# A change to a kernel

A Trainium2 kernel in raw Bass. Each change is traced through the code before it is run; then its result is given, and at the end why.

## The inputs

From the reference program:

~~~python
D_MODEL = 1024
BATCH = 1
SEQ = 256
DEPTH = 2
GRID_W = 64
CTX_LEN = 256
N_MIXERS = 3
Q_BLOCK = 128
ROPE_THETA = 10000.0
NORM_EPS = 1e-6
N_MOD = 6
MLA_HEADS = 8
MLA_Q_LORA = 512
MLA_KV_LORA = 256
MLA_NOPE = 128
MLA_ROPE = 64
MLA_V = 128
CONV_WIDTH = 3
CONV_DIM = D_MODEL
GQA_HEADS = 16
GQA_KV_HEADS = 8
GQA_HEAD_DIM = 128
MOE_GROUPS = 4
MOE_EXPERTS_PER_GROUP = 8
MOE_EXPERTS = MOE_GROUPS * MOE_EXPERTS_PER_GROUP
MOE_TOP_K = 2
MOE_FF = 512
MOE_BLOCK = 128
HEAD_DIM = 64
ATTN_Q_HEADS = D_MODEL // (2 * HEAD_DIM)
ATTN_KV_HEADS = max(1, ATTN_Q_HEADS // 4)
RET_HEADS = D_MODEL // (2 * HEAD_DIM)
ATTN_WIDTH = ATTN_Q_HEADS * HEAD_DIM
KV_WIDTH = ATTN_KV_HEADS * HEAD_DIM
RET_WIDTH = RET_HEADS * HEAD_DIM
MIX_WIDTH = ATTN_WIDTH + RET_WIDTH
IN_WIDTH = ATTN_WIDTH + 2 * KV_WIDTH + 4 * RET_WIDTH
WINDOW = 128
ATTN_BLOCK = 128
RET_CHUNK = 128
RET_THETA = 10000.0
D_FF = ((8 * D_MODEL // 3 + 127) // 128) * 128
LN_EPS = 1e-5
GN_EPS = 1e-6
def setup_inputs(seed=0):
    out = dict(first_inputs(seed))
    for name, value in second_inputs(seed + 1).items():
        if name != "x":
            out[name + "_2"] = value
    return out
def setup_inputs(seed=0):
    import zlib
    import numpy as np
    out = dict(_drawn_inputs(seed))
    spreads = {}
    factors = {'mla_g_q': 8.0,
     'mla_g_kv': 6.688,
     'moe_b_group': 12.473,
     'attn_sinks_2': 37.618,
     'norm_ffn_g': 3.768,
     'moe_b_expert': 6.032}
    for name, (base, spread) in spreads.items():
        noise = np.random.default_rng([zlib.crc32(name.encode()), seed]).standard_normal(out[name].shape)
        drawn = base * np.exp(spread * noise) if base else spread * noise
        out[name] = __import__('jax').numpy.asarray(drawn.astype(out[name].dtype))
    for name, factor in factors.items():
        out[name] = (out[name] * factor).astype(out[name].dtype)
    return out
~~~

## The kernel

This version passes the check below. Parts that the changes do not touch are left out, as marked.

~~~python
from contextlib import ExitStack
import concourse.bass as bass
import numpy as np
from concourse import mybir
F32 = mybir.dt.float32
F32R = mybir.dt.float32r
I32 = mybir.dt.int32
BF16 = mybir.dt.bfloat16
ACT = mybir.ActivationFunctionType
ALU = mybir.AluOpType
X = mybir.AxisListType.X
P = 128
# ... lines 13 to 30 left out
D_FF = 2816
FFT = D_FF // P
HD = 64
AH, AKV, RH = 8, 2, 8
ALPHA = (2 * LAYERS) ** 0.25
LN_EPS, GN_EPS = 1e-5, 1e-6
MASKED = -1e30
RING = 6
SLOT = 4096
RING_2 = 4
EXTRA = 4
AHEAD = 4
A_PLACE = RING + EXTRA
SPARE_PLACE = A_PLACE + 1
RING_2_ORDER = (1, 3, 2, 0)
SCRATCH = 256
UNIT = 1024
# ... lines 48 to 54 stand in the diff
    return EXPERTS + 2 * tokens // (CAP + 1) + 2
def shape_constants():
    f = np.float32
    ident = np.eye(P, dtype=f)
    ones = np.ones((P, P), f)
    before = np.triu(np.ones((P, P), f), 1)
    iota = np.tile(np.arange(P, dtype=f), (P, 1))
    lane = np.arange(P)[:, None] + P * np.arange(4)[None, :]
    place = np.concatenate([2 * lane + 1, 2 * lane + 2, lane + 1], axis=1).astype(f)
    half = (np.arange(P)[:, None] // CAP - 2).astype(f)
    base = np.concatenate([ident, ones, before, iota, place, half], axis=1)
    def angles(pos, half, theta):
        freq = theta ** (-np.arange(half, dtype=f) / f(half))
        return (pos.astype(f)[:, None] * freq[None, :].astype(f)).astype(f)
    rows, cols = np.repeat(np.arange(TL // GRID_W), GRID_W), np.tile(np.arange(GRID_W), TL // GRID_W)
    quarter = ROPE // 4
    ang = np.concatenate([angles(p, quarter, f(10000.0)).T for p in (rows, rows, cols, cols)], axis=0)
# ... lines 72 to 93 left out
            turn_r[b + 2 * i, b + 2 * i + 1] = 1.0
    head_mean = np.kron(np.eye(2, dtype=f), np.full((HD, HD), 1.0 / HD, f))
    q, k = np.arange(P)[:, None], np.arange(P)[None, :]
    own = np.where(q >= k, 0.0, MASKED).astype(f)
    prev = np.where(q - k + P < P, 0.0, MASKED).astype(f)
    mask = np.concatenate([own, prev, own], axis=1)
    log_gamma = np.log1p(-np.exp2(-5.0 - np.arange(RH, dtype=f))).astype(f)
    diff = np.arange(TL, dtype=f)[None, :] - np.arange(P, dtype=f)[:, None]
    decay = [np.where(diff >= 0, np.exp(np.maximum(diff, 0.0) * g), 0.0).astype(f) for g in log_gamma]
    mix = np.concatenate([np.cos(a), np.sin(a), np.cos(r), np.sin(r), turn_a, turn_r, head_mean, mask,
                          ones / f(D)] + decay, axis=1).astype(f)
    return base, mla, mix
VEC = {}
VEC_WIDTH = 0
for _name, _width in (("cond", 2 * KD), ("b_mod", 2 * 48), ("norm_mix", 2 * KD), ("norm_ffn", 2 * KD),
                      ("final", KD), ("g_q", 4), ("g_kv", 2), ("conv", 3 * KD), ("ln", LAYERS * 6 * KD),
                      ("router", 2 * KD * 36), ("router_bias", 2 * 36), ("sinks", LAYERS * AH)):
# ... lines 111 to 118 stand in the diff
    made = []
    def __init__(self, sem, base=0, per_turn=0):
        self.sem, self.base, self.n, self.per_turn = sem, base, base, per_turn
        Signal.made.append(self)
class Lane:
    def __init__(self, eng, line, spare):
        self.eng, self.line, self.spare, self.turn, self.last = eng, line, spare, None, None
    def wait(self, signal, value):
        value += signal.base
        if self.turn is not None and signal.per_turn:
            value = self.turn * signal.per_turn + value
        self.eng.wait_ge(signal.sem, value)
    def inc(self, ins, signal=None):
        signal = signal or self.line
        ins.then_inc(signal.sem, 1)
        signal.n += 1
        self.last = (signal, signal.n - signal.base)
# ... lines 136 to 141 left out
def program(nc, xT, vec, base_c, mla_c, mix_c, cond_c, w, out):
    ctx = ExitStack()
    with ctx:
# ... lines 145 to 177 left out
        ps = ctx.enter_context(nc.psum_tensor("ps", [P, 8, 512], F32))
# ... lines 179 to 202 left out
        loop_line = {"act": sig("loop_line_act", ACT_PER_LAYER), "dve": sig("loop_line_dve", DVE_PER_LAYER)}
        loads, frees, arrivals, place_of, before = [], [], [], [], []
# ... lines 205 to 214 left out
        def plan(src, shape, freed_by, at=None):
            n = len(loads)
            if at is None:
# ... lines 218 to 241 left out
        def slot_ready(L, n, later=0):
# ... lines 243 to 245 left out
        def begin(L, name):
            s = counters[name]
            if s:
                value = 3 * s
                if L.turn is not None:
# ... lines 251 to 270 left out
        class Opening:
            SLOTS = 4
            def __init__(self):
# ... lines 274 to 280 left out
                self.var = shared("norm_var", 1)
# ... lines 282 to 322 left out
            def act(self, L):
# ... lines 324 to 335 left out
                L.eng.wait_ge(self.var.sem, 1)
# ... lines 337 to 345 left out
            def dve(self, L):
# ... lines 347 to 353 left out
                L.inc(v.tensor_scalar(RS[:, 0, :], ps[:, 6, :], 1.0 / D, NORM_EPS, ALU.mult, ALU.add), self.var)
# ... lines 355 to 368 left out
        def stream_weights(L, weights, bank, signal, half_in=None):
# ... lines 370 to 420 left out
        WEIGHT_SUMS = SPARE[:, KD * (TL + 4):KD * (TL + 4) + 2 * RAW_UNITS].rearrange("p (u a) -> p u a", a=2)
# ... lines 422 to 424 left out
        def raw_columns(L, gain, bias):
            cols = RAW_HIGH[:, :, TL:TL + 4]
            L.inc(L.eng.tensor_scalar(cols[:, :, 0], gain, -1.0, None, ALU.mult))
            L.inc(L.eng.tensor_scalar(cols[:, :, 2], gain if bias is None else bias, 0.0 if bias is None else 1.0, None, ALU.mult))
# ... lines 429 to 431 left out
            if bias is None:
# ... lines 433 to 441 left out
        def raw_products(L, stage, u, bank):
            L.wait(stage.w_split, u + 1)
            wh, wl = stage.parts(u)
            for k in range(KD):
                if u == 0:
                    L.wait(stage.raw_split, k + 1)
# ... lines 448 to 450 left out
            L.inc(mm, stage.w_used)
        def correct_raw(L, stage, u, bank, o, signal=None):
            stage.units_used(L, u + 1)
# ... lines 454 to 459 left out
        class EarlyLayerNorm:
            FIRST = 4
            def __init__(self, i):
# ... lines 463 to 472 left out
                self.var = shared("norm_var", 1, 3)
# ... lines 474 to 476 left out
                self.raw = raw_stream(3, 1) if i == 2 else raw_stream(1, 1)
# ... lines 478 to 481 left out
            def own_tiles(self, L):
                return () if not self.raw or self.goes_on(L) else (KD - 1,)
# ... lines 484 to 498 left out
            def act_raw(self, L, k):
                if self.raw and self.goes_on(L):
                    L.wait(self.centred, k + 1)
                    keep_raw_high(L, LN_OFF[:, k, :], self.gain(k), k, self.raw)
            def dve_raw(self, L, k):
                if self.raw and self.goes_on(L):
                    keep_raw_low(L, LN_OFF[:, k, :], self.gain(k), k, self.raw)
# ... lines 506 to 511 left out
            def act(self, L):
                load_table(L, ACT.Sqrt)
                self.act_square(L, KD - 1)
                self.act_raw(L, KD - 1)
                L.wait(self.mean, 1)
                L.inc(L.eng.activation(LN_MEAN_SQ, ps[:, 6, 0:TL], ACT.Square), self.kept)
                L.inc(L.eng.copy(LN_MEAN, ps[:, 6, 0:TL]), self.kept)
                L.wait(self.var, 1)
                L.inc(L.eng.activation(RS[:, 0, 0:TL], RS[:, 0, 0:TL], ACT.Sqrt), self.std)
                stage, later = self.next
                on = self.goes_on(L)
                if on:
                    stage.round_weights(L, UNITS - 1, later)
                    if self.raw:
                        stage.round_weights(L, UNITS, later)
                for k in range(KD):
                    L.wait(self.scaled, k + 1)
                    L.inc(L.eng.activation(XT[:, k, 0:TL], XT[:, k, 0:TL], ACT.Identity,
# ... lines 530 to 539 stand in the diff
                    L.join()
                    other = XT[:, 0, 0:TL] if k == 1 else LN_SUM
                    L.inc(L.eng.tensor_tensor(LN_SUM, other, XT[:, k, 0:TL], ALU.add), self.ready if k == self.FIRST - 1 else None)
            def dve_centre(self, L, k):
                L.wait(self.kept, 1)
                L.inc(L.eng.tensor_tensor(LN_OFF[:, k, :], XT[:, k, 0:TL], LN_CENTRE, ALU.subtract), self.centred)
            def dve_sum(self, L, k):
                L.join()
                other = LN_OFF[:, self.FIRST, :] if k == self.FIRST + 1 else LN_SUM
                L.inc(L.eng.tensor_tensor(LN_SUM, other, LN_OFF[:, k, :], ALU.add), self.ready if k == KD - 2 else None)
            def dve_sum_square(self, L, k):
                L.wait(self.squares, k + 1)
                L.join()
                other = LN_SQ[:, 0, :] if k == 1 else LN_SQUARES
                L.inc(L.eng.tensor_tensor(LN_SQUARES, other, LN_SQ[:, k, :], ALU.add), self.ready if k == KD - 2 else None)
            def dve(self, L):
                for k in (KD - 2, KD - 1):
# ... lines 557 to 559 left out
                L.inc(L.eng.scalar_tensor_tensor(out=RS[:, 0, 0:TL], in0=ps[:, 7, 0:TL], scalar=LN_EPS / ALPHA ** 2, in1=LN_MEAN_SQ,
                                                 op0=ALU.add, op1=ALU.subtract), self.var)
                own = self.own_tiles(L)
                for k in own:
                    L.wait(self.kept, 3)
                    L.inc(L.eng.tensor_tensor(LN_OFF[:, k, :], LN_OFF[:, k, :], LN_MEAN, ALU.subtract))
                L.wait(self.std, 1)
                L.inc(L.eng.reciprocal(RS[:, 0, 0:TL], RS[:, 0, 0:TL]))
                L.join()
                stage, later = self.next
                on = self.goes_on(L)
                if self.raw and on:
                    stage.split_weights(L, UNITS - 1, later)
                for k in range(KD):
                    if k not in own:
                        L.wait(self.less_mean, k + 1)
                    L.inc(L.eng.scalar_tensor_tensor(out=XT[:, k, 0:TL], in0=LN_OFF[:, k, :],
                                                     scalar=LNP[:, 2 * self.i * KD + k:2 * self.i * KD + k + 1],
                                                     in1=RS[:, 0, 0:TL], op0=ALU.mult, op1=ALU.mult), self.scaled)
                    if k >= 2 and on:
# ... lines 580 to 590 stand in the diff
                if self.raw and self.goes_on(L):
                    L.wait(self.raw[1], KD)
                for k in range(KD):
                    if k in self.own_tiles(L):
                        continue
                    d = LN_OFF[:, k, :]
                    L.inc(L.eng.tensor_tensor(d, d, LN_MEAN, ALU.subtract), self.less_mean)
        x_high, x_split = sig("x_high"), sig("x_split")
        def stream_split(use, per_turn):
            return [Signal(s.sem, KD * use, 3 * KD * per_turn) for s in (x_high, x_split)]
        def stream_high(L, made, k, signals):
            L.wait(made, k + 1)
            L.inc(L.eng.copy(XS[:, 0, k, :], XT[:, k, 0:TL]), signals[0])
        def stream_low(L, k, signals):
            L.wait(signals[0], k + 1)
            L.inc(L.eng.tensor_tensor(XS[:, 1, k, :], XT[:, k, 0:TL], high(XS[:, 0, k, :]), ALU.subtract), signals[1])
        ROUTER_SHIFT = RS[:, 0, 0:KD * 36].rearrange("p (k n) -> p k n", k=KD)
# ... lines 608 to 610 left out
        class TokenNorm:
            def __init__(self, l):
# ... lines 613 to 616 left out
                self.var = shared("norm_var", 1)
# ... lines 618 to 678 left out
            def act(self, L):
                load_table(L, ACT.Sqrt)
                begin(L, "act")
                L.wait(self.var, 1)
                L.inc(L.eng.activation(TOKEN_ROOT, TOKEN_ROOT, ACT.Sqrt), self.std)
                end(L, "act")
            def dve(self, L):
                begin(L, "dve")
                L.wait(self.sums, 2)
                L.inc(L.eng.tensor_scalar(TOKEN_ROOT, ps[:, 5, 0:4].rearrange("p (t a) -> p t a", a=2)[:, :, 0], 1.0 / D, NORM_EPS,
                                          ALU.mult, ALU.add), self.var)
# ... lines 690 to 694 left out
        class Norm:
            def __init__(self, name, l, which, tokens):
                self.l, self.which, self.T = l, which, tokens
                plain = which == 2
                self.raw = raw_stream(0, 0)
# ... lines 700 to 702 left out
                self.var = shared("norm_var", 1)
# ... lines 704 to 717 left out
            def act_raw(self, L, k):
                keep_raw_high(L, XT[:, k, 0:TL], vcol("final", KD)[:, k:k + 1], k, self.raw)
            def dve_raw(self, L, k):
                keep_raw_low(L, XT[:, k, 0:TL], vcol("final", KD)[:, k:k + 1], k, self.raw)
            BUSY = {2: 4}
            def pe(self, L):
                if self is norms[4]:
                    self.before_sums = 3 * counters["pe"]
                    counters["pe"] += 1
                    return
                begin(L, "pe")
                keep_busy(L, self.BUSY.get(norms.index(self), 0), 7)
                end(L, "pe")
            def act(self, L):
                load_table(L, ACT.Sqrt)
                begin(L, "act")
                T = self.T
                if self is norms[4]:
                    for u in range(2, UNITS + 1):
                        ffns[0].round_weights(L, u)
                L.wait(self.var, 1)
                L.inc(L.eng.activation(RS[:, 0, 0:T], RS[:, 0, 0:T], ACT.Sqrt), self.std)
                if self is norms[2]:
                    for k in range(KD):
                        L.wait(self.scaled, k + 1)
# ... lines 743 to 751 stand in the diff
                T = self.T
                if self is norms[4]:
                    L.inc(L.eng.memset(LN_MEAN, 0.0))
                    for u in range(2, UNITS):
                        ffns[0].split_weights(L, u)
                L.wait(self.sums, 1)
                L.inc(L.eng.tensor_scalar(RS[:, 0, 0:T], ps[:, self.bank, 0:T], 1.0 / D, NORM_EPS, ALU.mult, ALU.add), self.var)
                if self is norms[4]:
                    ffns[0].split_weights(L, UNITS)
                if self is norms[2]:
                    conv.split_weights(L, 1)
                L.wait(self.std, 1)
                L.inc(L.eng.reciprocal(RS[:, 0, 0:T], RS[:, 0, 0:T]))
                L.join()
                for k in range(KD):
                    if self is norms[2]:
                        L.inc(L.eng.scalar_tensor_tensor(out=A[:, k, 0:T], in0=XT[:, k, 0:T], scalar=GAIN[self.l][:, self.which, k, 0:1],
                                                         in1=RS[:, 0, 0:T], op0=ALU.mult, op1=ALU.mult), self.scaled)
                    else:
                        L.inc(L.eng.scalar_tensor_tensor(out=XT[:, k, 0:T], in0=XT[:, k, 0:T],
                                                         scalar=vcol("final", KD)[:, k:k + 1], in1=RS[:, 0, 0:T],
# ... lines 773 to 778 stand in the diff
                        L.inc(L.eng.scalar_tensor_tensor(out=CONV_XS[:, 1, k, :], in0=A[:, k, 0:T], scalar=self.shift(k),
                                                         in1=high(CONV_XS[:, 0, k, :]), op0=ALU.add, op1=ALU.subtract), conv.x_split)
                    conv.split_weights(L, CONV_AHEAD)
# ... lines 782 to 793 stand in the diff
                self.mean = shared("ln_mean", 1, 3)
                self.centred = shared("ln_centred", KD, 3)
                self.squares = shared("norm_sq_act", KD, 3)
                self.sums = shared("norm_sums", 1, 3)
                self.var = shared("norm_var", 1, 3)
                self.std = shared("norm_std", 1, 3)
                self.scaled = shared("norm_scaled", KD, 3)
                self.done = shared("norm_done", KD, 3)
            def mean_tile(self, L, added, k, value=None):
                if k == 0:
                    L.eng.wait_ge(mix_in.sem, 32)
                L.wait(added, value or k + 1)
                mm = L.eng.matmul(ps[:, self.banks[0], 0:TL], MEAN, XT[:, k, 0:TL], start=k == 0, stop=k == KD - 1)
                if k == KD - 1:
                    L.inc(mm, self.mean)
            def pe_sums(self, L):
                for k in range(KD):
                    L.wait(self.squares, k + 1)
                    mm = L.eng.matmul(ps[:, self.banks[1], 0:TL], MEAN, LN_TILES[:, k, TL:TA], start=k == 0, stop=k == KD - 1)
                L.inc(mm, self.sums)
            def pe(self, L):
                end(L, "pe")
            def gain(self, k):
                return LNP[:, 2 * self.i * KD + k:2 * self.i * KD + k + 1]
            def act_raw(self, L, k):
                keep_raw_high(L, XT[:, k, 0:TL], self.gain(k), k, self.raw)
            def dve_raw(self, L, k):
                keep_raw_low(L, XT[:, k, 0:TL], self.gain(k), k, self.raw)
            def act(self, L):
                load_table(L, ACT.Sqrt)
                L.wait(self.mean, 1)
                L.inc(L.eng.copy(LN_MEAN, ps[:, self.banks[0], 0:TL]), self.mean_kept)
                for k in range(KD):
# ... lines 827 to 833 stand in the diff
                    L.wait(self.scaled, k + 1)
                    L.inc(L.eng.activation(XT[:, k, 0:TL], XT[:, k, 0:TL], ACT.Identity,
                                           bias=LNP[:, (2 * self.i + 1) * KD + k:(2 * self.i + 1) * KD + k + 1]), self.done)
# ... lines 837 to 854 stand in the diff
                for k in range(KD):
                    L.inc(L.eng.scalar_tensor_tensor(out=XT[:, k, 0:TL], in0=LN_TILES[:, k, 0:TL],
                                                     scalar=LNP[:, 2 * self.i * KD + k:2 * self.i * KD + k + 1],
                                                     in1=RS[:, 0, 0:TL], op0=ALU.mult, op1=ALU.mult), self.scaled)
                    if k >= 2:
# ... lines 860 to 866 stand in the diff
        COND_ROW = take(D)
        COND = take(KD * 32).rearrange("p (k n) -> p k n", k=KD)
        MLAC = take(2 * TL + P)
        SMALL = take(16)
        PTL = [take(4 * P).rearrange("p (k t) -> p k t", k=4) for _ in range(2)]
        CQ = take(4 * TL).rearrange("p (c t) -> p c t", c=4)
        KT = take(HEADS * TA).rearrange("p (h t) -> p h t", h=HEADS)
        V = take(4 * D).rearrange("p (t c) -> p t c", t=4)
        latents_at = take.used()
        CKV = take(2 * TA).rearrange("p (c t) -> p c t", c=2)
        after_latents = take(2 * TA)
        assert latents_at - HEADS * TA - 4 * D <= EXTRA_AT + SLOT
        KPE = take(TA)
        QRAW, T1, QR = (take(TL) for _ in range(3))
        QN = take(2 * TL).rearrange("p (j t) -> p j t", j=2)
        PL = [arena[:, latents_at + i * 2 * TA:latents_at + (i + 1) * 2 * TA].rearrange("p (j n) -> p j n", j=2) for i in range(2)]
        SQ = [after_latents[:, 0:TA], after_latents[:, TA:2 * TA]]
# ... lines 884 to 888 left out
        class Mla:
            PAIRS, UNITS_Q = 4, 8
            def __init__(self, later):
# ... lines 892 to 897 left out
                self.var = shared("norm_vars", 2)
# ... lines 899 to 930 left out
            def pe(self, L):
# ... lines 932 to 962 left out
                L.eng.wait_ge(self.var.sem, 1)
# ... lines 964 to 975 left out
                for t in range(4):
# ... lines 977 to 983 left out
                    if t == 1:
                        L.eng.wait_ge(self.var.sem, 2)
# ... lines 986 to 1082 left out
            def act(self, L):
# ... lines 1084 to 1086 left out
                for i in range(7):
# ... lines 1088 to 1095 left out
                    if i == 4:
                        L.eng.wait_ge(self.var.sem, 1)
                        L.inc(act.activation(RS[:, 0, :], RS[:, 0, :], ACT.Sqrt), self.std)
                for i in range(16):
                    if i == 8:
                        L.eng.wait_ge(self.var.sem, 2)
# ... lines 1102 to 1157 left out
            def dve(self, L):
# ... lines 1159 to 1165 left out
                def normalise_latents(i):
# ... lines 1167 to 1169 left out
                    L.inc(dve.tensor_scalar(rs, ps[:, 5 + i, 0:TL if i else TA], 1.0 / width, NORM_EPS, ALU.mult, ALU.add), self.var)
# ... lines 1171 to 1270 left out
        class Moe:
            def __init__(self, l, tokens, norm, order):
# ... lines 1273 to 1299 left out
                self.hidden = sig(f"moe{l}_hidden")
# ... lines 1301 to 1364 left out
            def pe(self, L):
# ... lines 1366 to 1422 left out
                def expert(turn, a):
# ... lines 1424 to 1427 left out
                    with pe.Fori(lo, hi) as b:
# ... lines 1429 to 1435 left out
                        mm.then_inc(self.hidden.sem, 1)
# ... lines 1437 to 1473 left out
                if self.next_norm is not norms[4]:
# ... lines 1475 to 1481 left out
            def act(self, L):
# ... lines 1483 to 1503 left out
                def expert(turn, a):
                    lo, hi = self.range_of(act, turn, a)
                    with act.Fori(lo, hi) as b:
                        act.wait_ge(self.hidden.sem, b + 1)
# ... lines 1508 to 1516 left out
                if self.next_norm is norms[2]:
                    for i in range(CONV_AHEAD):
                        conv.round_weights(L, i)
                if self.next_norm is norms[4]:
                    for u in range(2):
                        ffns[0].round_weights(L, u)
                for i, k in enumerate(self.ADDED):
                    L.wait(self.x_added, i + 1)
                    if self.next_norm is norms[4]:
# ... lines 1526 to 1528 left out
            def dve(self, L):
# ... lines 1530 to 1690 left out
                if self.next_norm is norms[4]:
                    raw_columns(L, vcol("final", KD), None)
                    ffns[0].split_weights(L, 0)
                for i in range(2):
                    L.wait(self.combined, i + 1)
                    for k in self.ADDED[4 * i:4 * i + 4]:
# ... lines 1697 to 1699 left out
                        if self.next_norm is norms[4] and k >= 2:
                            norms[4].dve_raw(L, k - 2)
                if self.next_norm is norms[2]:
                    conv.split_weights(L, 0)
                if self.next_norm is norms[4]:
                    for k in (KD - 2, KD - 1):
                        norms[4].dve_raw(L, k)
                    ffns[0].split_weights(L, 1)
# ... lines 1708 to 1724 left out
        class Conv:
# ... lines 1726 to 1743 left out
            def round_weights(self, L, i):
                if i % 4 == 0:
                    slot_ready(L, self.slots[i // 4])
                if i >= UNITS:
                    L.eng.wait_ge(self.tiles.sem, i - UNITS + 1)
                L.inc(L.eng.copy(self.parts(i)[0], self.unit(i)), self.w_high)
            def split_weights(self, L, i):
                L.wait(self.w_high, i + 1)
                high_part, low_part = self.parts(i)
                L.inc(L.eng.tensor_tensor(low_part, self.unit(i), high(high_part), ALU.subtract), self.w_split)
# ... lines 1754 to 1801 left out
            def act(self, L):
                act = L.eng
                begin(L, "act")
                for i in range(CONV_AHEAD + 1, UNITS):
                    self.round_weights(L, i)
                for i in range(4 * KD):
# ... lines 1808 to 1815 left out
                    if i + UNITS < 4 * KD:
                        self.round_weights(L, i + UNITS)
# ... lines 1818 to 1883 left out
        retained_at = KD * (TL + 4) + 2 * RAW_UNITS
# ... lines 1885 to 1911 left out
        class Ffn:
            def __init__(self, ln, use, gu, dn):
# ... lines 1914 to 1921 left out
                self.entry = lns[1] if use else None
                self.low_kept = shared("ffn_low_kept", 2 * FFT - RAW_UNITS, 2)
# ... lines 1924 to 1926 left out
                self.hidden = shared("ffn_hidden", FFT, 2)
# ... lines 1928 to 1946 left out
                n = self.first + FFT // 2 + m
                tiles = range(KD * third, min(KD * (third + 1), FFT))
                wv = slot(n)[:, 0:FFT * P].rearrange("p (k n) -> p k n", k=FFT)
                return n, wv[:, tiles.start:tiles.stop, :], tiles
            def parts(self, u):
                count = len(self.unit(u)[2])
                return [WS[:, j, u % UNITS, 0:count * P].rearrange("p (k n) -> p k n", k=count) for j in range(2)]
            def units_used(self, L, count):
                L.wait(self.w_used, count + UNITS)
            def round_weights(self, L, u, later=0):
                n, source, _ = self.unit(u)
                slot_ready(L, n, later)
                self.units_used(L, u + 1 - UNITS + later * SPLITS_PER_LAYER)
                L.inc(L.eng.copy(self.parts(u)[0], source), self.w_high)
            def split_weights(self, L, u, later=0):
                wh, wl = self.parts(u)
# ... lines 1963 to 1969 stand in the diff
                    wh, wl = self.parts(u)
                    tiles = self.unit(u)[2]
                    total = KD if u < 2 * FFT else FFT
                    for i, k in enumerate(tiles):
                        if u == RAW_UNITS:
                            L.wait(self.x_split, k + 1)
                        elif 2 * FFT <= u < 2 * FFT + 3:
                            L.wait(self.h_split, k + 1)
                        if u < FFN_UNITS - 3:
                            L.eng.matmul(ps[:, bank, :].rearrange("p (j t) -> p j t", j=2), wh[:, i, :], moving[:, :, k, :],
                                         start=k == 0, stop=False)
                        else:
                            for j in range(2):
                                L.eng.matmul(ps[:, bank, 0:TL], wh[:, i, :], moving[:, j, k, :], start=k == 0 and j == 0, stop=False)
# ... lines 1984 to 1992 stand in the diff
                    if u == 0 and not self.entry and L.turn == 0:
                        norms[4].pe_sums(L, moes[1].ADDED)
# ... lines 1995 to 2002 stand in the diff
                    if m >= 2:
                        L.wait(self.y_added, m - 1)
                    for third in range(3):
                        products(2 * FFT + 3 * m + third, 4 + m % 2, HS)
                        if m == self.ln.FIRST and third == 1:
                            self.ln.pe_centre(L)
                end(L, "pe")
            def act(self, L):
                act = L.eng
                def round_weights(u):
                    if u < FFN_UNITS:
                        self.round_weights(L, u)
                def round_hidden(f):
                    L.wait(self.hidden, f + 1)
                    L.inc(act.copy(HS[:, 0, f, :], HF[f % 2]), self.h_high)
                def keep_low(u, o, bank, signal):
                    self.units_used(L, u + 1)
# ... lines 2020 to 2032 stand in the diff
                        L.inc(act.activation(SA[f % 2], SA[f % 2], ACT.Silu, bias=WEIGHT_SUMS[:, 2 * f, 1:2]), self.silu)
                    else:
                        L.inc(act.activation(SA[f % 2], SA[f % 2], ACT.Silu), self.silu)
                        L.wait(self.h_split, f - 1)
                        keep_low(2 * f + 1, HF[f % 2], self.bank(2 * f + 1), self.low_kept)
                round_hidden(FFT - 1)
                for m in range(KD):
                    for third in range(3):
                        round_weights(2 * FFT + UNITS + 3 * m + third)
                        if m == self.ln.FIRST and third == 1:
                            self.ln.act_centre(L)
                        if m == KD - 3 and third == 0:
                            for k in range(4):
                                self.ln.act_square(L, k)
                            for k in range(2):
                                self.ln.act_raw(L, k)
# ... lines 2049 to 2057 left out
                stage, later = self.next
                for u in range(UNITS - 1):
                    if self.ln.goes_on(L):
                        stage.round_weights(L, u, later)
                    if u == 0:
                        self.ln.act_square(L, KD - 2)
                        for k in (KD - 3, KD - 2):
                            self.ln.act_raw(L, k)
                end(L, "act")
            def dve(self, L):
                v = L.eng
                def split_weights(u):
                    if u < FFN_UNITS:
                        self.split_weights(L, u)
                def sum_parts(u, o, signal=None):
                    L.wait(self.low_kept, u + 1 - RAW_UNITS)
                    L.inc(v.tensor_tensor(o, o, ps[:, self.bank(u), 0:TL], ALU.add), signal)
                def correct(u, o, signal=None):
                    correct_raw(L, self, u, self.bank(u), o, signal)
                def split_hidden(f):
                    L.wait(self.h_high, f + 1)
                    L.inc(v.tensor_tensor(HS[:, 1, f, :], HF[f % 2], high(HS[:, 0, f, :]), ALU.subtract), self.h_split)
# ... lines 2080 to 2090 stand in the diff
                    L.join()
                    if raw:
                        L.inc(v.scalar_tensor_tensor(out=HF[f % 2], in0=HF[f % 2], scalar=WEIGHT_SUMS[:, 2 * f + 1, 1:2],
                                                     in1=SA[f % 2], op0=ALU.add, op1=ALU.mult), self.hidden)
                    else:
                        L.inc(v.tensor_tensor(HF[f % 2], SA[f % 2], HF[f % 2], ALU.mult), self.hidden)
                split_hidden(FFT - 1)
                stage, later = self.next
                on = self.ln.goes_on(L)
                if self.ln.raw and on:
                    raw_columns(L, LNP[:, 2 * self.ln.i * KD:(2 * self.ln.i + 1) * KD],
                                LNP[:, (2 * self.ln.i + 1) * KD:(2 * self.ln.i + 2) * KD])
                for m in range(KD):
                    for third in range(3):
                        split_weights(2 * FFT + UNITS + 3 * m + third)
                        if m == KD - 3 and third == 0:
                            for k in range(1, 4):
# ... lines 2108 to 2122 left out
                    else:
                        if on:
                            stage.split_weights(L, 0, later)
                        self.ln.dve_sum_square(L, m - 1)
                        if on:
                            stage.split_weights(L, 1, later)
# ... lines 2129 to 2142 left out
                if on:
                    for u in range(2, UNITS - 1):
                        stage.split_weights(L, u, later)
# ... lines 2146 to 2148 left out
        class Mixer:
# ... lines 2150 to 2152 left out
            def __init__(self, ln):
# ... lines 2154 to 2161 left out
                self.raw = shared("rope_raw", 13, 1)
# ... lines 2163 to 2182 left out
                self.var = sig("mix_var", 2)
# ... lines 2184 to 2217 left out
            def round_weights(self, L, u, later=0):
                n, source = self.unit(u)
                slot_ready(L, n, later)
                self.units_used(L, u + 1 - UNITS + later * SPLITS_PER_LAYER)
                L.inc(L.eng.copy(self.parts(u)[0], source), self.w_high)
            def split_weights(self, L, u, later=0):
                high_part, low_part = self.parts(u)
                L.wait(self.w_high, u + 1 + later * SPLITS_PER_LAYER)
                L.inc(L.eng.tensor_tensor(low_part, self.unit(u)[1], high(high_part), ALU.subtract), self.w_split)
# ... lines 2227 to 2246 left out
            def pe(self, L):
                pe = L.eng
                def products(u, out_ap, x_ready=None):
                    L.wait(self.w_split, u + 1)
                    high_part, low_part = self.parts(u)
                    for k in range(KD):
                        if x_ready:
                            L.wait(x_ready, k + 1)
                        for weights, x in ((high_part, 0), (high_part, 1), (low_part, 0)):
                            mm = pe.matmul(out_ap, weights[:, k, :], XS[:, x, k, :], start=k == 0 and x == 0 and weights is high_part,
                                           stop=k == KD - 1 and weights is low_part)
                    L.inc(mm, self.w_used)
                def project(i):
                    if i >= 2:
                        L.wait(self.raw, i - 1)
# ... lines 2262 to 2270 left out
                def turn(i):
                    L.wait(self.raw, i + 1)
# ... lines 2273 to 2282 left out
                def retention_values(q):
# ... lines 2284 to 2288 left out
                    for t in range(2):
                        for i in range(2):
                            k = 2 * q + i
                            for weights, x in ((high_part, 0), (high_part, 1), (low_part, 0)):
                                mm = pe.matmul(ps[:, 5 + t, :], XS[:, x, k, t * P:(t + 1) * P], weights[:, i, :],
                                               start=k == 0 and x == 0 and weights is high_part,
                                               stop=k == KD - 1 and weights is low_part)
# ... lines 2296 to 2332 left out
                L.wait(lns[0].var, 1)
# ... lines 2334 to 2390 left out
                def y_products(m, k, last=False):
# ... lines 2392 to 2394 left out
                    for weights, x in ((high_part, 0), (high_part, 1), (low_part, 0)):
                        mm = pe.matmul(self.y_tile(m), weights[:, k - first, cols], YS[:, k, x, :],
                                       start=m % 2 == 0 and k == 0 and x == 0 and weights is high_part,
                                       stop=m % 2 == 1 and k == KD - 1 and weights is low_part)
# ... lines 2399 to 2451 left out
            def act(self, L):
                act = L.eng
                begin(L, "act")
                def keep_raw(i):
                    part, u = self.ROTATED[i][0], self.unit_of(i)
                    if u is None:
# ... lines 2458 to 2463 left out
                    L.inc(act.activation(RAW[i % 2], self.tile(i), ACT.Copy, scale=scale), self.raw)
                    if u is not None:
                        self.round_weights(L, u + UNITS)
# ... lines 2467 to 2481 left out
                for i in range(self.STEPS):
                    if i < self.VALUE_STEP:
                        keep_raw(i)
                    elif i < self.STEPS - 1:
                        self.round_weights(L, VALUE_UNIT + UNITS + i - self.VALUE_STEP)
                    if i == 0:
                        for u in (RAW_GATES + 2, RAW_GATES + 3):
                            self.round_weights(L, u)
# ... lines 2490 to 2508 left out
                def root(half):
                    L.wait(self.var, half + 1)
# ... lines 2511 to 2514 left out
                self.round_weights(L, Y_UNIT + 3)
# ... lines 2516 to 2524 left out
                self.round_weights(L, B_UNIT)
                square(1)
                self.round_weights(L, B_UNIT + 1)
                root(1)
                self.round_weights(L, B_UNIT + 2)
                round_gated(0)
                self.round_weights(L, B_UNIT + 3)
                round_gated(1)
                for i in range(4):
                    ffns[1].round_weights(L, i)
# ... lines 2535 to 2538 left out
            def dve(self, L):
# ... lines 2540 to 2542 left out
                def rotate(i):
                    part, t = self.ROTATED[i]
                    cos, sin = (COS_A, SIN_A) if i < 5 else (COS_R, SIN_R)
                    L.wait(self.raw, i + 1)
# ... lines 2547 to 2632 left out
                def variance(half):
# ... lines 2634 to 2636 left out
                    L.inc(v.tensor_scalar(ROOTS[:, half, :], ROOTS[:, half, :], 1.0 / HD, GN_EPS, ALU.mult, ALU.add), self.var)
# ... lines 2638 to 2674 left out
                for i in range(4):
# ... lines 2676 to 2679 left out
                    if i < 2:
                        ffns[1].split_weights(L, i)
# ... lines 2682 to 2686 left out
        later = LaterMods()
# ... lines 2688 to 2696 left out
        ffns = [Ffn(lns[0], 0, "ffn1_w_gu_2", "ffn1_w_down_2")]
        mixer = Mixer(lns[1])
        ffns.append(Ffn(lns[2], 1, "ffn2_w_gu_2", "ffn2_w_down_2"))
        ffns[0].next = lns[0].next = (mixer, 0)
        lns[1].next = (ffns[1], 0)
        ffns[1].next = lns[2].next = (ffns[0], 1)
        for l in range(LAYERS):
            before_layer = [s.n for s in slot_in]
            ffns[0].plan(l)
            mixer.plan(l)
            ffns[1].plan(l)
# ... lines 2708 to 2711 left out
        layer = [ffns[0], lns[0], mixer, lns[1], ffns[1], lns[2]]
# ... lines 2713 to 2715 left out
        def _(sp):
# ... lines 2717 to 2719 left out
            def load(n):
                if before[n] is not None and frees[before[n]][1]:
# ... lines 2722 to 2730 left out
            while n < len(loads):
                moe = next((m for m in moes if m.first == n), None)
                if moe is None:
# ... lines 2734 to 2736 left out
                for n in range(moe.first, moe.first + 3 * AHEAD):
                    if place_of[n] == late[2] and moe is moes[1]:
                        sp.wait_ge(conv.tiles.sem, conv.y_first)
                    if place_of[n] == late[0]:
                        if moe is moes[0]:
# ... lines 2742 to 2751 left out
                def load_expert(turn, a):
                    e = turn * AHEAD + a
                    blocks = blocks_through(e)
                    sp.wait_ge(moe.hidden.sem, blocks)
# ... lines 2756 to 2807 left out
        def _(pe):
            L = Lane(pe, line["pe"], spare)
            pe.sem_inc(ffns[0].w_used.sem, UNITS)
# ... lines 2811 to 2820 left out
        def _(dve):
# ... lines 2822 to 2829 left out
            for l in range(LAYERS):
# ... lines 2831 to 2839 left out
                assert loop_line["dve"].n == (DVE_PER_LAYER, DVE_LAST)[l], (l, loop_line["dve"].n)
# ... lines 2841 to 2897 left out
~~~

## The check

Each version is built for the chip and then run in the instruction-level simulator with its race detector on. The run must end, and the outputs must be finite and agree with the reference within bounds. A version can fail by a data race, a semaphore race, a deadlock, NaN or inf, wrong values, a read of memory that it has not written, or a refusal by the build. The simulator fills memory that was never written with NaN and refuses most reads of bytes that still belong to an earlier tile. The race detector takes semaphore waits and drains, with what follows from them, as order. Queue order serves between TensorE's matmuls and transposes, except in the row-tile case below; on another engine it does not order a compute instruction's write after an earlier compute instruction's read, whatever the distance. It also counts as data races, when nothing orders them, two engines on one PSUM bank and 32-partition quadrant, reads included; two matmuls from different row tiles of one tiling mode into one bank and quadrant; and two Pool instructions in which different Q7 cores both read or both write the same 16 partitions, the cores being counted from each operand's start partition. A wait on an engine's compute instruction covers its earlier compute instructions. Most reads of SBUF or PSUM bytes last written under another tensor's name are refused, padding included.

## Change 1, to the kernel above

~~~diff
--- before.py
+++ after.py
@@ -48,7 +48,7 @@
 UNITS = (RING - RING_2) * SLOT // (2 * UNIT)
 MIXER_UNITS = 4 * 5 + KD
 CONV_AHEAD = 2
-RAW_UNITS = 4
+RAW_UNITS = 6
 FFN_UNITS = 2 * FFT + KD * 3
 FIRST_BYTE = SCRATCH + 256
 def blocks_of(tokens):
@@ -111,8 +111,8 @@
     VEC[_name] = VEC_WIDTH
     VEC_WIDTH += _width
 ACT_PER_LAYER = 7
-DVE_PER_LAYER = 172
-DVE_LAST = 169
+DVE_PER_LAYER = 180
+DVE_LAST = 177
 SPLITS_PER_LAYER = 2 * FFN_UNITS + MIXER_UNITS
 assert SPLITS_PER_LAYER % UNITS == 0
 class Signal:
@@ -530,10 +530,12 @@
                                            bias=LNP[:, (2 * self.i + 1) * KD + k:(2 * self.i + 1) * KD + k + 1]), self.done)
                     if k and on:
                         stream_high(L, self.done, k - 1, self.split)
+                    if k == 3 and on and stage is ffns[0]:
+                        stage.round_weights(L, UNITS + 1, later)
                 if on:
                     stream_high(L, self.done, KD - 1, self.split)
-                    if self.raw:
-                        stage.round_weights(L, UNITS + 1, later)
+                    for u in (2, 3) if stage is ffns[0] else (1,):
+                        stage.round_weights(L, UNITS + u, later)
                 end(L, "act")
             def dve_first(self, L, k):
                 if k:
@@ -580,11 +582,13 @@
                         stream_low(L, k - 2, self.split)
                     if k == 3 and on and self.raw:
                         stage.split_weights(L, UNITS, later)
+                    if k == 6 and on and stage is ffns[0]:
+                        stage.split_weights(L, UNITS + 1, later)
                 if on:
                     for k in (KD - 2, KD - 1):
                         stream_low(L, k, self.split)
-                if on:
-                    stage.split_weights(L, UNITS + 1, later)
+                    for u in (2, 3) if stage is ffns[0] else (1,):
+                        stage.split_weights(L, UNITS + u, later)
                 end(L, "dve")
             def pool(self, L):
                 L.wait(self.kept, 3)
@@ -743,9 +747,11 @@
                         L.inc(L.eng.activation(CONV_XS[:, 0, k, :], A[:, k, 0:T], ACT.Identity, bias=self.shift(k)), conv.x_high)
                     conv.round_weights(L, CONV_AHEAD)
                 else:
+                    ffns[0].round_weights(L, UNITS + 1)
                     for k in range(KD):
                         stream_high(L, self.scaled, k, self.split)
-                    ffns[0].round_weights(L, UNITS + 1)
+                    for u in (UNITS + 2, UNITS + 3):
+                        ffns[0].round_weights(L, u)
                 end(L, "act")
             def dve(self, L):
                 begin(L, "dve")
@@ -773,6 +779,8 @@
                                                          op0=ALU.mult, op1=ALU.mult), self.scaled)
                         if k >= 2:
                             stream_low(L, k - 2, self.split)
+                        if k == 4:
+                            ffns[0].split_weights(L, UNITS + 1)
                 if self is norms[2]:
                     for k in range(KD):
                         L.eng.wait_ge(conv.x_high.sem, k + 1)
@@ -782,12 +790,13 @@
                 if self.which == 2:
                     for k in (KD - 2, KD - 1):
                         stream_low(L, k, self.split)
-                    ffns[0].split_weights(L, UNITS + 1)
+                    for u in (UNITS + 2, UNITS + 3):
+                        ffns[0].split_weights(L, u)
                 end(L, "dve")
         class LayerNorm:
             def __init__(self, i):
                 self.i = i
-                self.banks = (2, 3)
+                self.banks = (0, 1)
                 self.split = stream_split(i + 1, 1)
                 self.raw = raw_stream(2, 1)
                 self.mean_kept = sig("ln1_mean_kept", 1)
@@ -827,7 +836,8 @@
                     L.wait(self.centred, k + 1)
                     L.inc(L.eng.activation(LN_TILES[:, k, TL:TA], LN_TILES[:, k, 0:TL], ACT.Square), self.squares)
                 stage, later = self.next
-                stage.round_weights(L, UNITS, later)
+                for u in (UNITS, UNITS + 1):
+                    stage.round_weights(L, u, later)
                 L.wait(self.var, 1)
                 L.inc(L.eng.activation(RS[:, 0, 0:TL], RS[:, 0, 0:TL], ACT.Sqrt), self.std)
                 for k in range(KD):
@@ -837,18 +847,19 @@
                     if k:
                         stream_high(L, self.done, k - 1, self.split)
                 stream_high(L, self.done, KD - 1, self.split)
-                stage.round_weights(L, UNITS + 1, later)
+                for u in (UNITS + 2, UNITS + 3):
+                    stage.round_weights(L, u, later)
                 end(L, "act")
             def dve(self, L):
                 L.wait(self.mean_kept, 1)
                 for k in range(KD):
                     L.inc(L.eng.tensor_tensor(LN_TILES[:, k, 0:TL], XT[:, k, 0:TL], LN_MEAN, ALU.subtract), self.centred)
                 stage, later = self.next
-                stage.split_weights(L, UNITS - 2, later)
-                stage.split_weights(L, UNITS - 1, later)
+                for u in (UNITS - 2, UNITS - 1, UNITS):
+                    stage.split_weights(L, u, later)
                 L.wait(self.sums, 1)
                 L.inc(L.eng.tensor_scalar(RS[:, 0, 0:TL], ps[:, self.banks[1], 0:TL], LN_EPS / ALPHA ** 2, None, ALU.add), self.var)
-                stage.split_weights(L, UNITS, later)
+                stage.split_weights(L, UNITS + 1, later)
                 L.wait(self.std, 1)
                 L.inc(L.eng.reciprocal(RS[:, 0, 0:TL], RS[:, 0, 0:TL]))
                 L.join()
@@ -860,7 +871,8 @@
                         stream_low(L, k - 2, self.split)
                 for k in (KD - 2, KD - 1):
                     stream_low(L, k, self.split)
-                stage.split_weights(L, UNITS + 1, later)
+                for u in (UNITS + 2, UNITS + 3):
+                    stage.split_weights(L, u, later)
                 end(L, "dve")
         take = carver()
         take(2 * TL)
@@ -1963,7 +1975,7 @@
                 L.wait(self.w_high, u + 1 + later * SPLITS_PER_LAYER)
                 L.inc(L.eng.tensor_tensor(wl, self.unit(u)[1], high(wh), ALU.subtract), self.w_split)
             def bank(self, u):
-                return 2 * (u // 2 % 3) + u % 2
+                return 2 * ((u // 2 + 1) % 4) + u % 2
             def pe(self, L):
                 def products(u, bank, moving):
                     L.wait(self.w_split, u + 1)
@@ -1984,9 +1996,6 @@
                         mm = L.eng.matmul(ps[:, bank, 0:TL], wl[:, i, :], moving[:, 0, k, :], start=False, stop=k == total - 1)
                     L.inc(mm, self.w_used)
                 for u in range(RAW_UNITS):
-                    if u == 2 and self.entry:
-                        L.wait(self.entry.var, 1)
-                        L.wait(self.entry.mean_kept, 1)
                     raw_products(L, self, u, self.bank(u))
                     if u == 0 and self.entry:
                         self.entry.pe_sums(L)
@@ -1995,8 +2004,11 @@
                         L.eng.wait_ge(stages_done.sem, norms[4].before_sums)
                         L.eng.sem_inc(stages_done.sem, 1)
                 for u in range(RAW_UNITS, 2 * FFT):
-                    if u >= 6:
-                        L.wait(self.hidden, u // 2 - 2)
+                    if u == RAW_UNITS and self.entry:
+                        L.wait(self.entry.var, 1)
+                        L.wait(self.entry.mean_kept, 1)
+                    if u >= 8:
+                        L.wait(self.hidden, u // 2 - 3)
                     products(u, self.bank(u), XS)
                 L.wait(self.hidden, FFT - 1)
                 for m in range(KD):
@@ -2020,13 +2032,14 @@
                     L.inc(act.copy(o, ps[:, bank, TL:2 * TL]), signal)
                 for f in range(FFT):
                     raw = 2 * f < RAW_UNITS
-                    if f:
+                    if f > 1:
                         round_weights(UNITS + 2 * f)
                     if not raw:
                         L.wait(self.hidden, f - 1)
                         keep_low(2 * f, SA[f % 2], self.bank(2 * f), self.low_kept)
                     if f:
                         round_hidden(f - 1)
+                    if f > 1:
                         round_weights(UNITS + 2 * f + 1)
                     L.wait(self.summed, f + 1)
                     if raw:
@@ -2080,11 +2093,12 @@
                 for f in range(FFT):
                     raw = 2 * f < RAW_UNITS
                     part = correct if raw else sum_parts
-                    if f:
+                    if f > 1:
                         split_weights(UNITS + 2 * f)
                     part(2 * f, SA[f % 2], self.summed)
                     if f:
                         split_hidden(f - 1)
+                    if f > 1:
                         split_weights(UNITS + 2 * f + 1)
                     part(2 * f + 1, HF[f % 2])
                     L.wait(self.silu, f + 1)
~~~

### Trace

1. The diff, hunk by hunk.
 - `RAW_UNITS` 4 to 6: gate/up units 4 and 5 join the raw path, and `WEIGHT_SUMS` gains two units.
 - `DVE_PER_LAYER` 172 to 180 and `DVE_LAST` 169 to 177: counts of the DVE loop line.
 - `EarlyLayerNorm.act` and `.dve`: with `stage is ffns[0]`, unit `UNITS+1` is rounded and split earlier, and units `UNITS+2`, `UNITS+3` follow. Other stages keep `UNITS+1`.
 - `Norm` (`norms[4]`): the same move for `ffns[0]`.
 - `LayerNorm`: `banks` from (2, 3) to (0, 1); units `UNITS` to `UNITS+3` are prepared here.
 - `Ffn.bank`: from three bank pairs to four.
 - `Ffn.pe`: the `entry.var` and `entry.mean_kept` waits move from u = 2 to u = 6; the `hidden` wait becomes `u >= 8`, value `u // 2 - 3`.
 - `Ffn.act` and `.dve`: the weight steps in the f loop start at f = 2.

2. Unit order. `UNITS` = (6 - 4) * 4096 / 2048 = 4. Previously the norms prepared units up to 5, and f = 1 took `UNITS + 2` = 6 and 7. Now the norms reach `UNITS + 3` = 7 and f = 2 takes 8 and 9. Could a unit be skipped or repeated? `LayerNorm` ACT rounds 4, 5, then 6, 7; DVE splits 2, 3, 4, then 5, then 6, 7. `norms[4]` ACT rounds 2, 3, 4, then 5, then 6, 7. The early norm does 3, 4, 5 (at k = 3), then 6, 7 with `later`. The sequences are consecutive, so `w_high` and `w_split` values still name the intended units.

3. Could the earlier rounding deadlock? `units_used(L, u + 1 - UNITS ...)` makes unit 5 wait for the use of units 0 and 1. In `LayerNorm.act`, unit 5 stands before the `var` wait. PE performs raw unit 0, then `entry.pe_sums`, then raw unit 1; the sums need `squares`, already issued by ACT. DVE splits unit 4 before `sums`, which needs ACT's round of 4 and hence PE's unit 0 only. Unit 1 needs its own earlier split. Nothing printed closes a cycle.

4. The new bank map, `2 * ((u // 2 + 1) % 4) + u % 2`, by f = u // 2: f = 0 has banks 2, 3; f = 1 has 4, 5; f = 2 has 6, 7; f = 3 has 0, 1; f = 4 has 2, 3. Reuse comes four pairs later. At u = 8 the wait is `hidden` >= 1, the end of f = 0, whose banks were 2, 3. At u = 24 (f = 12, banks 2, 3) it is 9, the end of f = 8, also banks 2, 3. At u = 42 (f = 21) it is 18, the end of f = 17: (18 % 4) * 2 = 4. Reuse inside the gate/up loop is covered.

5. Entry side. `LayerNorm` keeps its mean in bank 0 and sums in bank 1. The first gate/up use is u = 6, after `L.wait(self.entry.var, 1)` and `L.wait(self.entry.mean_kept, 1)`. The DVE read of bank 1 and the ACT copy of bank 0 are therefore done. Raw units 0 to 5 use banks 2 to 7 and miss banks 0 and 1. This closes.

6. Banks 6, 7 at u = 4, 5 after the early norm. Its last readers are the ACT square and copy of `ps[:, 6, 0:TL]` and the DVE read of `ps[:, 7, 0:TL]`. PE's u = 4 waits for `w_split` of unit `UNITS`, split at k = 3 on DVE, after the var read. That split waits for `w_high`, incremented by ACT after its bank 6 reads. A wait on an engine's compute instruction covers its earlier compute instructions, so both readers are ordered. For `norms[4]`, whose bank number is left out, the split of unit 4 likewise follows the var read on DVE.

7. The other end of the gate/up loop. The down products use fixed banks: `products(2 * FFT + 3 * m + third, 4 + m % 2, HS)`. The first is u = 44, m = 0, bank 4. Which gate/up pair last held banks 4, 5? `FFT` = 2816 / 128 = 22, so f ends at 21. Old map: f = 20 had 20 % 3 = 2, banks 4, 5, and f = 21 had banks 0, 1. New map: f = 20 has 21 % 4 = 1, banks 2, 3, and f = 21 has 22 % 4 = 2, banks 4, 5. Units 42 and 43 now lie in the down banks.

8. Does a wait hold u = 44 until f = 21 is read? Before the loop stands `L.wait(self.hidden, FFT - 1)`, value 21, raised at the end of f = 20. For m = 0 the `y_added` wait is skipped (`if m >= 2`). `products` waits for `w_split` 45, the split of unit 44; DVE does that at f = 20 (`UNITS + 2 * f` = 44), before f = 21. The tile wait `h_split`, k + 1, covers k = 0 to 7 in unit 44, values 1 to 8. The value for hidden tile 21 is not met until the third down unit, u = 46.

9. The readers of bank 4 for f = 21: on ACT, `keep_low(2 * f, SA[f % 2], self.bank(2 * f), self.low_kept)` copies `ps[:, 4, TL:2 * TL]`; on DVE, `sum_parts(42)` adds `ps[:, 4, 0:TL]`. On DVE that add comes after hidden 21, the very increment that releases PE. PE's u = 44, k = 0, `start=True` then writes bank 4 with no wait on `low_kept`, `summed` or hidden 22. The matmul and the DVE add are two engines on one bank and all quadrants, unordered. The Trainium skill's PSUM page says such pairs must be guarded by bank and quadrant and are not arbitrated. Each pass through an FFN meets this.

10. Bank 5: u = 47 (m = 1) follows u = 46, whose `h_split` waits reach 22. Hidden tile 21 is then complete and both f = 21 readers are done, so that bank is ordered. Only bank 4 is exposed.

11. Remaining counts. `DVE_PER_LAYER` rises by 8, that is 2 per newly raw unit over two FFNs and two units; the body of `correct_raw` is partly left out, so the number cannot be recounted, but the figure is uniform. The growth of `WEIGHT_SUMS` is four columns.

12. Forecast: step 9 shows an unordered PE write and DVE read of bank 4 in the first FFN, with no line closing it. The overwritten partial product might also spoil values, but the race is met first. The build-time count is a lesser doubt. A data race is expected.

Verdict before the run: it fails with a data race (chance of passing: 4 in 100).

### Result

The version failed with a data race.

~~~text
PsumBankConflict: PSUM bank conflict (core 0): PE WRITE(ps) and the earlier Activation READ(ps) both use PSUM bank 4, partitions 0-31, and nothing orders them: the earlier instruction is Activation instruction #586 and engine PE is only synchronized with Activation instructions through #584.
Prior Instruction I-1994 : ACT TensorCopy wait:S[split_used]>=47 out=[dt.float32@arena_60_set+11520:[[17496, 128], [1, 256]]] in=[dt.float32@ps_set+2304:[[4096, 128], [1, 256]]]  update:S[ffn_low_kept]++1
Current Instruction I-7864 :  PE Matmult wait:S[ffn_h_split]>=1 out=[dt.float32@ps_set+2048:[[4096, 128], [1, 512]]] in=[dt.float32r@HS_70_set:[[11264, 128], [5632, 2], [1, 256]], dt.float32r@WS_73_set:[[8192, 128], [1, 128]]] start_tensor_calc=True stop_tensor_calc=False tile_size=(128, 128) tile_position=(0, 0) 
~~~

## Trying a fix

Step 9 found this fault. The message's PE write at `ps_set+2048` is unit 44; its ACT read at `ps_set+2304`, behind `split_used` >= 47 (unit 42), is `keep_low(42)`. `hidden` 22 is ordered after this copy and both DVE adds, so PE must wait for it.

~~~diff
--- before.py
+++ after.py
@@ -2011,5 +2011,5 @@
                         L.wait(self.hidden, u // 2 - 3)
                     products(u, self.bank(u), XS)
-                L.wait(self.hidden, FFT - 1)
+                L.wait(self.hidden, FFT)
                 for m in range(KD):
                     if m >= 2:
~~~

`hidden` 22 follows `sum_parts(43)`, which waits for ACT's last low copy, so banks 4 and 5 are free. No cycle arises: the weights rounded at f = 21, units 46 and 47, need only units 42 and 43 used, both before the wait. No signal count changes. The remaining risk is `LayerNorm` in banks 0 and 1 beside the mixer's left-out y tiles, which the first race could have hidden. Chance of passing: 77 in 100.

The patched version passed the check.

The pass confirms that waiting for `hidden` 22 removes the race and causes no deadlock. It also clears, in the simulator, the forecast's doubt about `LayerNorm` on banks 0 and 1; the patched version was not run on a chip. The patch cures the fault and keeps the change whole. It gives up the overlap of units 44 and 45 with the end of f = 21, slightly more than bank 4 needs: `summed` 22 already follows both its readers.

## Why change 1 failed

The rule is in the Trainium skill's PSUM page: no unordered pair of engines on one bank and quadrant. A chip is exposed too: collisions spoil reads, and a matmul that came first would overwrite an unread partial sum (not run).

Before the change, f = 21 held banks 0 and 1 and f = 20 held 4 and 5, so `L.wait(self.hidden, FFT - 1)` covered the last readers of both down banks.

The trace in hindsight. The trace's forecast was right. Step 9 decided it, built on the bank arithmetic of step 7 and the waits of step 8. It listed both readers and stressed the DVE add; the message names the ACT copy of the same unit.

Step 6 for `norms[4]` and step 11's count rested partly on left-out lines. The patched version keeps the preparation order, the bank map and the DVE counts, so its pass bears out steps 3, 6 and 11 in the simulator. Step 10's clearing of bank 5 holds by the code.

To carry over. When a rotation of PSUM banks is changed, work out which bank its last trip holds and compare it with the next phase's fixed banks; a wait one short of the full count covers only the trips up to the last but one.
